# A change to a kernel

A Trainium2 kernel in Tile. Each change is traced through the code before it is run; then its result is given, and at the end why.

## The inputs

From the reference program:

~~~python
D_MODEL = 1024
BATCH = 1
SEQ = 2048
DEPTH = 1
N_Q_HEADS = 8
N_KV_HEADS = 2
HEAD_DIM = 64
WINDOW = 128
ATTN_BLOCK = WINDOW
ROPE_THETA = 10000.0
MLSTM_HEADS = 4
MLSTM_HEAD_DIM = 128
MLSTM_CHUNK = 64
CONV_WIDTH = 4
D_FF = -(-8 * D_MODEL // (3 * 256)) * 256
NORM_EPS = 1e-6
ATTN_Q_WIDTH = N_Q_HEADS * HEAD_DIM
ATTN_KV_WIDTH = N_KV_HEADS * HEAD_DIM
MLSTM_WIDTH = MLSTM_HEADS * MLSTM_HEAD_DIM
IN_SPLIT_SIZES = (ATTN_Q_WIDTH, ATTN_KV_WIDTH, ATTN_KV_WIDTH,
                  MLSTM_WIDTH, MLSTM_WIDTH, MLSTM_WIDTH, MLSTM_WIDTH,
                  MLSTM_HEADS, MLSTM_HEADS, D_MODEL, D_MODEL)
IN_WIDTH = sum(IN_SPLIT_SIZES)
kernel_name = 'hybrid_swa_sink_mlstm_gated_block'
~~~

The reference program's inputs, by name, type and shape:

~~~text
x: float32 [1, 2048, 1024]
c: float32 [1, 1024]
positions: int32 [1, 2048]
w_ada: float32 [1, 1024, 6144]
b_ada: float32 [1, 6144]
g_pre_mix: float32 [1, 1024]
g_post_mix: float32 [1, 1024]
w_in: float32 [1, 1024, 4872]
b_if: float32 [1, 8]
conv_w: float32 [1, 4, 1024]
conv_b: float32 [1, 1024]
attn_sinks: float32 [1, 8]
mlstm_norm_w: float32 [1, 512]
w_branch_attn: float32 [1, 512, 1024]
w_branch_mlstm: float32 [1, 512, 1024]
w_out: float32 [1, 1024, 1024]
g_pre_ffn: float32 [1, 1024]
g_post_ffn: float32 [1, 1024]
w_ffn_gate: float32 [1, 1024, 2816]
w_ffn_up: float32 [1, 1024, 2816]
w_ffn_down: float32 [1, 2816, 1024]
~~~

## The kernel

This version passes the check below. Parts that the changes do not touch are left out, as marked.

~~~python
import math
from contextlib import ExitStack
import numpy as np
import concourse.bass as bass
import concourse.tile as tile
from concourse import mybir
from concourse.masks import make_identity
F32 = mybir.dt.float32
F32R = mybir.dt.float32r
I32 = mybir.dt.int32
U32 = mybir.dt.uint32
AF = mybir.ActivationFunctionType
ALU = mybir.AluOpType
AX = mybir.AxisListType
PSUM = bass.MemoryType.PSUM
P = 128
S = 2048
D = 1024
KD = D // P
TB = 512
NT = TB // P
NBLK = S // TB
FF = 2816
NFF = FF // P
T2 = 1024
NP = NFF // 2
HQ, HKV, HD = 8, 2, 64
GQ = HQ // HKV
MH, MD = 4, 128
EPS = 1e-6
NEG = -1.0e30
L_X, L_HT = 16000.0, 1400.0
L_ROPE, L_ROPEK, L_QK, L_ATT2 = 5000.0, 2100.0, 1500.0, 3500.0
L_GATE, L_SCAN = 1800.0, 3000.0
L_SOFT, L_PT, L_PV = 8000.0, 1300.0, 1000.0
L_ML, L_KW, L_OUT, L_STATE = 3200.0, 2600.0, 1500.0, 1500.0
L_S, L_LN = 1800.0, 5000.0
ADA = [(0, 256, (0,)), (256, 256, ()), (512, 256, ()), (768, 256, ())]
ADA_AHEAD = (1, 3, 4)
C_Q, C_K, C_QM, C_KM, C_VM, C_OM, C_IF, C_GA, C_GM = 0, 512, 768, 1280, 1792, 2304, 2816, 2824, 3848
PI = math.pi
def _parts(value, bits):
    out, rest = [], value
    for b in bits:
        if b is None:
            out.append(float(np.float32(rest)))
            break
        e = math.floor(math.log2(abs(rest))) if rest else 0
        q = 2.0 ** (e - b + 1)
        part = math.floor(rest / q) * q
        out.append(part)
        rest -= part
    return out
def decoder_block(ctx: ExitStack, tc: tile.TileContext, a: dict, out: bass.AP, dbg=None):
    nc = tc.nc
    V, A, G, T = nc.vector, nc.scalar, nc.gpsimd, nc.tensor
# ... lines 57 to 59 left out
    const = ctx.enter_context(tc.tile_pool(name="const", bufs=1))
    const.tile([P, 8], F32, name="const_end")
    small = ctx.enter_context(tc.tile_pool(name="small", bufs=2))
    small.tile([P, 8], F32, name="small_end", bufs=1)
    wpool = ctx.enter_context(tc.tile_pool(name="wpool", bufs=2))
    hpool = ctx.enter_context(tc.tile_pool(name="hpool", bufs=1))
    bpool = ctx.enter_context(tc.tile_pool(name="bpool", bufs=9))
    ps_acc = ctx.enter_context(tc.tile_pool(name="ps_acc", bufs=4, space=PSUM))
    ps_mix = ctx.enter_context(tc.tile_pool(name="ps_mix", bufs=4, space=PSUM))
    mpool = p1.enter_context(tc.tile_pool(name="mpool", bufs=1))
    tpool = p1.enter_context(tc.tile_pool(name="tpool", bufs=1))
    opool = ctx.enter_context(tc.tile_pool(name="opool", bufs=1, side="right"))
    kvp = p1k.enter_context(tc.tile_pool(name="kvp", bufs=1, side="right"))
    uid = [0]
    def nm(s):
        uid[0] += 1
        return f"{s}{uid[0]}"
    def acc_tile():
        return ps_acc.tile([P, 512], F32, tag="acc", name=nm("acc"))
    def mix_tile():
        return ps_mix.tile([P, 512], F32, tag="mix", name=nm("mix"))
    def tx(shape, dtype=F32):
        return tpool.tile(shape, dtype, tag="tx", name=nm("tx"), bufs=6)
    def tm(shape, dtype=F32):
        return mpool.tile(shape, dtype, tag="tm", name=nm("tm"), bufs=9)
    def big(shape, dtype=F32):
        t = bpool.tile([P, 2048], dtype, tag="big", name=nm("big"))
        return t.rearrange("p (k c) -> p k c", k=shape[0])
    w_ada = a["w_ada"][0]
    def load_x(src, big, i):
        xb = big([2, D])
        nc.sync.dma_start(xb, src[i * 256:(i + 1) * 256, :].rearrange("(t p) c -> p t c", p=P))
        return xb
    def load_ada(c0, n):
        kn = 2048 // n
        raws = {0: [], 1: []}
        for k0 in range(0, KD, 4):
            for part in (0, 1):
                if k0 % kn == 0:
                    raws[part].append(big([kn, n]))
                nc.sync.dma_start(raws[part][-1][:, k0 % kn:k0 % kn + 4, :],
                                  w_ada[:, part * D + c0:part * D + c0 + n].rearrange("(p k) c -> p k c", k=KD)[:, k0:k0 + 4, :])
        return {part: [raws[part][k // kn][:, k % kn, :] for k in range(KD)] for part in (0, 1)}
# ... lines 103 to 119 left out
    c_sb = const.tile([P, KD], F32, name="c_sb")
    nc.sync.dma_start(c_sb, a["c"].rearrange("o (p k) -> (o p) k", k=KD))
    b_if = const.tile([P, 8], F32, name="b_if")
    nc.sync.dma_start(b_if, a["b_if"].to_broadcast([P, 8]))
    sinks = const.tile([P, HQ], F32, name="sinks")
    nc.sync.dma_start(sinks, a["attn_sinks"].to_broadcast([P, HQ]))
    ada_raws = {c0: load_ada(c0, n) for c0, n, _ in ADA[:ADA_AHEAD[0]]}
    ident = const.tile([P, P], F32, name="ident")
    make_identity(nc, ident)
    ones = const.tile([P, P], F32, name="ones")
    V.memset(ones, 1.0)
    m_prev = const.tile([P, P], F32, name="m_prev")
    G.affine_select(out=m_prev, in_=ones, pattern=[[1, P]], compare_op=ALU.is_gt, fill=0.0, base=0, channel_multiplier=-1)
    mt_cur = const.tile([P, P], F32, name="mt_cur")
    G.affine_select(out=mt_cur, in_=ones, pattern=[[1, P]], compare_op=ALU.is_ge, fill=0.0, base=0, channel_multiplier=-1)
    mt_prev = const.tile([P, P], F32, name="mt_prev")
    V.tensor_scalar(mt_prev, mt_cur, -1.0, 1.0, op0=ALU.mult, op1=ALU.add)
    cneg = const.tile([P, P], F32, name="cneg")
    V.tensor_scalar(cneg, mt_prev, NEG, None, op0=ALU.mult)
    negc = const.tile([P, P], F32, name="negc")
    G.memset(negc, NEG)
    nhalf = const.tile([P, 4], F32, name="nhalf")
    G.memset(nhalf, -0.5)
    half_pi = const.tile([P, 1], F32, name="half_pi")
    G.memset(half_pi, PI / 2)
    inv_freq = const.tile([P, HD // 2], F32, name="inv_freq")
# ... lines 146 to 148 left out
    cols = const.tile([P, P], F32, name="cols")
# ... lines 150 to 152 left out
    def col(name, i=0, n=1):
        return cols[:, off[name] + i:off[name] + i + n]
# ... lines 155 to 158 left out
    pos = const.tile([P, S // P], F32, name="pos")
    V.tensor_copy(pos, psp[:, :S // P])
    now = [0.0]
    streams = []
    def mm(o, lhsT, rhs, start, stop, resumed=False):
        n = int(np.prod(rhs.shape[1:]))
        now[0] += max(110.0, n * 0.422) if rhs.dtype == F32R else max(218.0, n * 1.7)
        return T.matmul(o, lhsT=lhsT, rhs=rhs, start=start, stop=stop, skip_group_check=resumed)
    def transpose(o, i):
        now[0] += 110.0
        k = i.shape[0]
        T.transpose(o, i, ident[:k, :k])
    def spawn(gen, delay=0.0):
        st = [now[0] + delay, gen, False, False]
        streams.append(st)
        return st
    def step(st):
        try:
            r = next(st[1])
            r, st[3] = r if isinstance(r, tuple) else (r, False)
            st[0] = now[0] + r
        except StopIteration:
            st[2] = True
            streams.remove(st)
    def tick(banks=True):
        while True:
            due = [st for st in streams if st[0] <= now[0] and (banks or not st[3])]
            if not due:
                return
            step(min(due, key=lambda st: st[0]))
    def finish(sts):
        for st in sts:
            while not st[2]:
                now[0] = max(now[0], min(q[0] for q in streams))
                tick()
    RAWC = KD * 264
    def raw_tile(shape):
        n = int(np.prod(shape))
        t = wpool.tile([P, RAWC], F32, tag="raw", name=nm("raw"))
        return t[:, :n].rearrange("p (k c) -> p k c", k=shape[0])
    def split_tile(name):
        return wpool.tile([P, 1024], F32R, tag="split", name=nm(name), bufs=4)
    def split(src, shape, pair_heads=False, eng=V):
        n = int(np.prod(shape))
        hi, lo = split_tile("whi"), split_tile("wlo")
# ... lines 204 to 216 left out
        def __init__(self, load):
            self.load, self.tile, self.left = load, None, 0
    class Piece:
        def __init__(self, raw, view, shape, mms, pair_heads=False):
            self.raw, self.view, self.shape, self.mms, self.pair_heads = raw, view, shape, mms, pair_heads
            self.wt = None
            raw.left += 1
    def mm3(ps, l, r, first, last):
        mm(ps, l[0], r[0], first, False)
        mm(ps, l[0], r[1], False, False)
        mm(ps, l[1], r[0], False, last)
    def raw_cols(w, nk, c0, n):
        def load():
            t = raw_tile([nk, n])
            nc.sync.dma_start(t, w[:, c0:c0 + n].rearrange("(k p) c -> p k c", p=P))
            return t
        return Raw(load)
    def raw_rows(w, k0, nk, c0):
        def load():
            t = raw_tile([nk, 512])
            nc.sync.dma_start(t, w[k0 * P:(k0 + nk) * P, c0:c0 + 512].rearrange("(k p) c -> p k c", p=P))
            return t
        return Raw(load)
    def feature_tile(raw, view, k, i, rhs, evac):
        def mms(wt):
            ps = acc_tile()
            for kk in range(k):
                mm3(ps, (wt[0][:, kk, :], wt[1][:, kk, :]), rhs(kk), kk == 0, kk == k - 1)
                yield
            evac(i, ps)
        return Piece(raw, view, [k, P], mms)
    def feature_tiles(w, k, c0, n, rhs, evac):
        for i0 in range(0, n, 2):
            raw = raw_cols(w, k, c0 + i0 * P, 2 * P)
            for j in range(2):
                yield feature_tile(raw, lambda t, j=j: t[:, :, j * P:(j + 1) * P], k, i0 + j, rhs, evac)
    def token_group(srcs, nk, n, lhs, evac, pair_heads=False, stagger=1):
        acc = []
        srcs = list(srcs)
        held = []
        def make(si, k0, kc):
            def mms(wt):
                if not acc:
                    acc.extend(acc_tile() for _ in range(NT))
                held.append((wt, k0, kc))
                if len(srcs) - stagger <= si < len(srcs) - 1:
                    return
                for t in range(NT):
                    for w_, k0_, kc_ in held:
                        for j in range(kc_):
                            kk = k0_ + j
                            mm3(acc[t][:, :n], lhs(kk, t), (w_[0][:, j, :], w_[1][:, j, :]), kk == 0, kk == nk - 1)
                            yield
                    if si == len(srcs) - 1:
                        evac(t, acc[t])
                held.clear()
            return mms
        for si, (raw, view, k0, kc) in enumerate(srcs):
            yield Piece(raw, view, [kc, n], make(si, k0, kc), pair_heads)
    def srcs_rows(w, nk, c0):
        for k0 in range(0, nk, 4):
            kn = min(4, nk - k0)
            raw = raw_rows(w, k0, kn, c0)
            for j in range(0, kn, 2):
                yield raw, (lambda t, j=j: t[:, j:j + 2, :]), k0 + j, 2
# ... lines 282 to 284 left out
        raws = []
# ... lines 286 to 288 left out
        nload = nsplit = 0
# ... lines 290 to 316 left out
    s1 = const.tile([P, KD], F32, name="s1")
    s2 = const.tile([P, KD], F32, name="s2")
    b1 = const.tile([P, 48], F32, name="b1")
    V.tensor_scalar(b1, cols[:, off["b_ada"]:off["b_ada"] + 48], 1.0, None, op0=ALU.add)
    sh1 = const.tile([P, KD], F32, name="sh1")
    sh2 = const.tile([P, KD], F32, name="sh2")
    gg_m = mpool.tile([P, D], F32, name="gg_m")
# ... lines 324 to 349 left out
    def ada_terms(acc, raw, k0, kn):
        for k in range(kn):
            c_ = c_sb[:, k0 + k:k0 + k + 1]
            if k0 + k == 0:
                V.tensor_scalar(acc, raw[:, k, :], c_, None, op0=ALU.mult)
            else:
                V.scalar_tensor_tensor(acc, raw[:, k, :], c_, acc, op0=ALU.mult, op1=ALU.add)
    def ada_first(c0, n, raws, on_pe):
        t0, nt = c0 // P, n // P
        acc = [tm([P, n]) for _ in range(2)]
        pt = mix_tile()
# ... lines 361 to 376 left out
    def ada_stream(parts, gap):
        for part, kind in parts:
            for ch in range(4):
                c0 = part * D + ch * 256
                acc = small.tile([P, 256], F32, tag="acc_ada", name=nm("acc_ada"), bufs=1)
# ... lines 382 to 393 left out
    def rsqrt_of_sumsq(ss, n, r=None):
        ms = small.tile([P, 4], F32, tag="ms", name=nm("ms"), bufs=4)
        V.tensor_scalar(ms[:, :n], ss, 1.0 / D, EPS, op0=ALU.mult, op1=ALU.add)
        if r is None:
            r = small.tile([P, 4], F32, tag="rs", name=nm("rs"), bufs=6)
        G.tensor_tensor(r[:, :n], ms[:, :n], nhalf[:, :n], op=ALU.pow)
        return r
    WHOLE = mybir.DependencyInfo(mybir.DependencyClass.Sync, mybir.DependencyReason.DATA)
    H = {}
    def hprep(key, src, big, s_c, sh_c, first=False):
        hi = hpool.tile([P, KD, TB], F32R, tag="hhi", name=nm("hhi"))
        lo = hpool.tile([P, KD, TB], F32R, tag="hlo", name=nm("hlo"))
# ... lines 406 to 408 left out
        for i in range(2):
            xb = xbs[i]
            ss = small.tile([P, 4], F32, tag="ss", name=nm("ss"), bufs=4)
# ... lines 412 to 433 left out
    rx = const.tile([P, S // P], F32, name="rx")
    def residual_out(nk, lhs, w, keep, resid, gg, dst, t0, late=None):
        st = {}
        def evac(hf, t, ps):
            if not st:
                st["ss"] = small.tile([P, 8], F32, tag="ss8", name=nm("ss8"), bufs=2)
# ... lines 440 to 455 left out
        def norm_and_add(t, y):
            ss = st["ss"]
            s = small.tile([P, 1], F32, tag="ss1", name=nm("ss1"), bufs=4)
            V.tensor_tensor(s, ss[:, t:t + 1], ss[:, 4 + t:5 + t], op=ALU.add)
            r = rsqrt_of_sumsq(s, 1)
            sx = small.tile([P, 2], F32, tag="sx", name=nm("sx"), bufs=4)
# ... lines 462 to 478 left out
    def load_rows(src):
        def rows(t, c):
            xr = unit() if "pool" in F else tx([P, 512])
            nc.sync.dma_start(xr, src[t * P:(t + 1) * P, c])
            return xr
        return rows
    x1 = [tc.dram_tile([TB, D], F32, name=f"x1_{b}") for b in range(NBLK)]
    def rope_tables(b):
        def t_():
            return tx([P, NT, 32])
# ... lines 489 to 491 left out
        MAG = 1.5 * 2.0 ** 23
        def rnd(dst, src, step, scale=None):
            if scale is None:
                V.tensor_scalar(dst, src, MAG * step, None, op0=ALU.add)
            else:
                V.tensor_scalar(dst, src, scale, MAG * step, op0=ALU.mult, op1=ALU.add)
            V.tensor_scalar(dst, dst, -MAG * step, None, op0=ALU.add)
        first = True
        for e in (20, 8):
            rnd(t1, y, 2.0 ** e)
# ... lines 502 to 515 left out
            V.scalar_tensor_tensor(fr, t1, fc * sc, fr, op0=ALU.mult, op1=ALU.add)
            first = False
        rnd(t1, fr, 1.0)
        V.tensor_tensor(fr, fr, t1, op=ALU.subtract)
        p1, p2, p3 = _parts(2.0 * PI, (12, 12, None))
        def reduce_(z):
            rnd(t1, z, 1.0, scale=1.0 / (2.0 * PI))
            for p_ in (p1, p2, p3):
                V.scalar_tensor_tensor(z, t1, -p_, z, op0=ALU.mult, op1=ALU.add)
# ... lines 525 to 530 left out
        sin = small.tile([P, NT, 32], F32, tag="sin", name=nm("sin"), bufs=1)
        cos = small.tile([P, NT, 32], F32, tag="cos", name=nm("cos"), bufs=1)
# ... lines 533 to 535 left out
    kth = kvp.tile([P, P + TB], F32R, name="kth")
    ktl = kvp.tile([P, P + TB], F32R, name="ktl")
    vat = kvp.tile([P, NT + 1, P], F32, name="vat")
    vmt = kvp.tile([P, NT, MH, MD + 1], F32, name="vmt")
    for t in range(NT):
        V.memset(vmt[:, t, :, MD:MD + 1], 1.0)
    hist = kvp.tile([P, 8, 3], F32, name="hist")
    V.memset(hist, 0.0)
    gt = kvp.tile([P, NT, 36], F32, name="gt")
    V.memset(gt, 0.0)
    rw = kvp.tile([68, TB], F32, name="rw")
    V.memset(rw, 0.0)
    mrow = kvp.tile([MH, TB + 1], F32, name="mrow")
    V.memset(mrow, 0.0)
    kvp.tile([P, 48], F32, name="kvp_end")
    C = {}
    def c_tile(n):
        C[n] = kvp.tile([P, MH, MD + 1], F32, tag="cst", name=nm("cst"), bufs=3)
        return C[n]
    hp0 = hprep(0, x_d[0:TB, :], big, s1, sh1, first=True)
    next(hp0)
    tables = {}
    def first_h(c0, n, on_pe):
        ada_first(c0, n, ada_raws[c0], on_pe)
        for _ in range(n // P):
            next(hp0)
    w_ba = a["w_branch_attn"][0]
    w_bm = a["w_branch_mlstm"][0]
    def block(b):
        R = {}
        def lhs_h(kk, t):
            return tuple(p_[:, kk, t * P:(t + 1) * P] for p_ in H[b])
        def rhs_h(kk):
            return tuple(p_[:, kk, :] for p_ in H[b])
        def big_of(key, dtype=F32):
            if key not in R:
                R[key] = big([4, TB], dtype)
            return R[key]
        def rope(ps, heads, t):
            sin, cos = tables[b]
            W = heads * HD
# ... lines 577 to 591 left out
        def q_stream(t, y):
            yield L_ROPE
            qth, qtl = big_of("qth", F32R), big_of("qtl", F32R)
            pt = mix_tile()
            for j in range(GQ):
                transpose(pt[:, j * P:(j + 1) * P], y[:, j * P:(j + 1) * P])
            pv = pt.rearrange("p (j t) -> p j t", j=GQ)
            hi = qth[:, :, t * P:(t + 1) * P]
            A.activation(hi, pv, AF.Copy, scale=HD ** -0.5)
            V.scalar_tensor_tensor(qtl[:, :, t * P:(t + 1) * P], pv, HD ** -0.5, hi.bitcast(F32), op0=ALU.mult, op1=ALU.subtract)
        R["qk"] = []
        def evac_q(t, ps):
            R["qk"].append(spawn(q_stream(t, rope(ps, HQ, t))))
        yield from token_group(srcs_rows(w_in, KD, C_Q), KD, 512, lhs_h, evac_q, pair_heads=True)
        def carry():
            if b > 0:
                V.tensor_copy(kth[:, :P], kth[:, TB:TB + P].bitcast(F32))
                V.tensor_copy(ktl[:, :P], ktl[:, TB:TB + P].bitcast(F32))
                V.tensor_copy(vat[:, 0, :], vat[:, NT, :])
        yield carry
        if b == 2:
            yield lambda: F.update(hc=spawn(h_combine(0, STAGED, 8500.0)))
        def load_kv():
            raw = raw_tile([KD, 264])
            nc.sync.dma_start(raw[:, :, :256], w_in[:, C_K:C_K + 256].rearrange("(k p) c -> p k c", p=P))
            nc.sync.dma_start(raw[:, :, 256:], w_in[:, C_IF:C_IF + 8].rearrange("(k p) c -> p k c", p=P))
            return raw
        def k_stream(t, y):
            yield L_ROPEK
            pt = mix_tile()
            transpose(pt[:, :P], y)
            hi = kth[:, (t + 1) * P:(t + 2) * P]
            A.copy(hi, pt[:, :P])
            V.tensor_tensor(ktl[:, (t + 1) * P:(t + 2) * P], pt[:, :P], hi.bitcast(F32), op=ALU.subtract)
        def evac_kv(t, ps):
            V.tensor_tensor(gt[:, t, 0:4], ps[:, 256:260], b_if[:, 0:4], op=ALU.add)
            V.tensor_tensor(gt[:, t, 32:36], ps[:, 260:264], b_if[:, 4:8], op=ALU.add)
            A.copy(vat[:, t + 1, :], ps[:, 128:256])
            R["qk"].append(spawn(k_stream(t, rope(ps, HKV, t))))
        raw_kv = Raw(load_kv)
        yield from token_group([(raw_kv, (lambda r, j=j: r[:, j:j + 2, :]), j, 2) for j in range(0, KD, 2)], KD, 264, lhs_h, evac_kv)
        def gates():
            fv = gt[:, :, 32:36]
            e_, u_, d_, l_, n_ = [small.tile([P, NT, 4], F32, tag=f"sp{i}", name=nm("sp"), bufs=1) for i in range(5)]
# ... lines 636 to 663 left out
            sm = small.tile([MH, 8], F32, tag="sm", name=nm("sm"), bufs=1)
# ... lines 665 to 670 left out
            mp = small.tile([P, MH, 8], F32, tag="mp", name=nm("mp"), bufs=1)
# ... lines 672 to 676 left out
            cl = small.tile([P, NT, 3, 4], F32, tag="cl", name=nm("cl"), bufs=1)
# ... lines 678 to 680 left out
            ex = small.tile([P, 3, NT, MH], F32, tag="ex", name=nm("ex"), bufs=1)
# ... lines 682 to 687 left out
        def attention(t):
            qth, qtl = R["qth"], R["qtl"]
            yah, yal = big_of("yah", F32R), big_of("yal", F32R)
            first = b == 0 and t == 0
            qs = slice(t * P, (t + 1) * P)
            k0 = P if first else 0
            ks = slice(t * P + k0, t * P + 2 * P)
            mx = small.tile([P, HQ], F32, tag="mx", name=nm("mx"))
            nm_ = small.tile([P, HQ], F32, tag="nmx", name=nm("nmx"))
            sums = small.tile([P, HQ], F32, tag="sums", name=nm("sums"))
            es = small.tile([P, HQ], F32, tag="es", name=nm("es"))
            banks = {}
            sc = {g: tm([P, GQ, P]) for g in range(2)}
            for jj in range(2):
                for g in range(2):
                    banks[g, jj] = mix_tile()
                for u in range(2):
                    j = 2 * jj + u
                    for lt, rt, st_, sp_ in ((qth, kth, True, False), (qth, ktl, False, False), (qtl, kth, False, True)):
                        for g in range(2):
                            pr = slice(g * 64, (g + 1) * 64)
# ... lines 709 to 734 left out
            for g in range(2):
                pt = mix_tile()
                for j in range(GQ):
                    transpose(pt[:, j * P:(j + 1) * P], sc[g][:, j, :])
                pc = tm([P, GQ, P])
                ptv = pt.rearrange("p (j q) -> p j q", j=GQ)
                masked = V.tensor_tensor(pc, ptv, mt_cur.unsqueeze(1).to_broadcast([P, GQ, P]), op=ALU.mult)
                pcs.append(pc)
                if not first:
                    pp = tm([P, GQ, P])
                    masked = V.tensor_tensor(pp, ptv, mt_prev.unsqueeze(1).to_broadcast([P, GQ, P]), op=ALU.mult)
# ... lines 746 to 748 left out
            for src_, tt, st_, sp_ in ((pcs, t + 1, True, first), (pps, t, False, True)):
                for g, p_ in enumerate(src_):
                    ins = mm(yps[g * 64:(g + 1) * 64, :], vat[:, tt, g * 64:(g + 1) * 64], p_.rearrange("p j q -> p (j q)"), st_, sp_)
                    if st_ and g == 0:
                        tc.add_manual_dep(ins.ins, masked.ins.name, WHOLE, reason="both heads' products together")
# ... lines 754 to 757 left out
        def attention_pair(ts):
            for t in ts:
                yield from attention(t)
                yield 500.0
        def stage2():
            finish(R["qk"])
            R["att"] = [spawn(attention_pair((0, 2)), L_QK), spawn(attention_pair((1, 3)), L_QK + L_ATT2)]
            R["gs"] = [spawn(gates(), L_QK)]
            if b == 0:
                R["ada_m"] = [spawn(ada_stream([(2, "gate")], 5000.0))]
        yield stage2
        def evac_v(t, ps):
            A.copy(vmt[:, t, :, :MD], ps.rearrange("p (h d) -> p h d", h=MH))
        yield from token_group(srcs_rows(w_in, KD, C_VM), KD, 512, lhs_h, evac_v)
        def evac_ga(i, ps):
            A.copy(big_of(("ga", i // 4))[:, i % 4, :], ps)
        yield from feature_tiles(w_in, KD, C_GA, KD, rhs_h, evac_ga)
        def evac_qk(i, ps):
# ... lines 776 to 786 left out
            V.scalar_tensor_tensor(dst, ac, 1.0 if i < 4 else MD ** -0.5, sg, op0=ALU.mult, op1=ALU.mult)
        yield lambda: finish(R["att"] + R["gs"])
        yield from feature_tiles(w_in, KD, C_QM, 8, rhs_h, evac_qk)
        def evac_o(i, ps):
            om = big_of("om")[:, i, :]
            A.activation(om, ps, AF.Sigmoid)
            V.tensor_scalar(om, om, col("norm_w", i), None, op0=ALU.mult)
        yield from feature_tiles(w_in, KD, C_OM, 4, rhs_h, evac_o)
        def chunk_state(c):
# ... lines 796 to 820 left out
            for hh in range(MH):
                mm(pcn[hh // 2][:, (hh % 2) * 129:(hh % 2) * 129 + 129], kw[:, hh, :], vmt[:, c, hh, :], True, True)
            for hh in range(MH):
                o = pcn[hh // 2][:, (hh % 2) * 129:(hh % 2) * 129 + 129]
# ... lines 825 to 828 left out
        def chunk_out(c):
# ... lines 830 to 836 left out
            for hh in range(MH):
                mm(pS[:, hh * P:(hh + 1) * P], km[:, hh, cs], qm[:, hh, cs], True, True)
            V.tensor_tensor(wd, pS.rearrange("p (h t) -> p h t", h=MH), wd, op=ALU.mult)
            yield L_S
            den = small.tile([P, MH], F32, tag="den", name=nm("den"))
            st = small.tile([P, MH, 6], F32, tag="st", name=nm("st"))
            mv = small.tile([P, MH, 2], F32, tag="mv", name=nm("mv"))
            vr = small.tile([P, MH], F32, tag="vr", name=nm("vr"))
            pn = [mix_tile() for _ in range(2)]
            for hh in range(MH):
                o = pn[hh // 2][:, (hh % 2) * 129:(hh % 2) * 129 + 129]
                if n_ > 0:
                    mm(o, qs_[:, hh, :], C[n_][:, hh, :], True, False)
                mm(o, wd[:, hh, :], vmt[:, c, hh, :], n_ == 0, True)
            for hh in range(MH):
                V.bn_stats(st[:, hh, :], pn[hh // 2][:, (hh % 2) * 129:(hh % 2) * 129 + P])
# ... lines 853 to 862 left out
            cf = small.tile([P, MH], F32, tag="cf", name=nm("cf"))
# ... lines 864 to 877 left out
        def mlstm():
            outs = []
            for c in range(NT):
                yield from chunk_state(c)
                outs.append(spawn(chunk_out(c), L_OUT))
                yield L_STATE
            R["outs"] = outs
        def stage4():
            for i in range(2):
                A.activation(R["ga", i], R["ga", i], AF.Sigmoid)
            R["ml"] = [spawn(mlstm(), L_ML)]
        yield stage4
        def branch_tiles(w, perm, rhs, evac):
            for i0 in range(0, KD, 4):
                def load(i0=i0):
                    raw = raw_tile([4, 512])
                    if perm:
                        for g in range(2):
                            nc.sync.dma_start(raw[g * 64:(g + 1) * 64],
                                              w[g * 256:(g + 1) * 256, i0 * P:i0 * P + 512].rearrange("(j d) c -> d j c", d=64))
                    else:
                        nc.sync.dma_start(raw, w[:, i0 * P:i0 * P + 512].rearrange("(k p) c -> p k c", p=P))
                    return raw
                raw = Raw(load)
                for i2 in range(0, 4, 2):
                    def mms(wt, i=i0 + i2):
                        hi, lo = rhs()
                        for j in range(2):
                            ps = acc_tile()
                            for kk in range(4):
                                mm3(ps, tuple(p_[:, kk, j * P:(j + 1) * P] for p_ in wt), (hi[:, kk, :], lo[:, kk, :]), kk == 0, kk == 3)
                                yield
                            evac(i + j, ps)
                    yield Piece(raw, (lambda t, i2=i2: t[:, :, i2 * P:(i2 + 2) * P]), [4, 256], mms)
        def evac_a(i, ps):
            g_ = R["ga", i // 4][:, i % 4, :]
            V.tensor_tensor(g_, ps, g_, op=ALU.mult)
        yield from branch_tiles(w_ba, True, lambda: (R["yah"], R["yal"]), evac_a)
        def evac_gm(i, ps):
            A.copy(big_of(("gm", i // 4))[:, i % 4, :], ps)
        yield from feature_tiles(w_in, KD, C_GM, KD, rhs_h, evac_gm)
        def stage5():
            finish(R["ml"])
            finish(R["outs"])
            if b + 1 == NBLK:
                finish(R_ada[1:])
                finish([F["hc"]])
                open_hc()
                for n_, i_ in (("11", 0), ("11", 1), ("21", 0), ("21", 1), ("T2", 0), ("T2", 1), ("T4", 0)):
                    fetch(n_, i_)
            for i in range(2):
                A.activation(R["gm", i], R["gm", i], AF.Sigmoid)
        yield stage5
        def evac_m(i, ps):
            g_ = R["gm", i // 4][:, i % 4, :]
            hi, lo = big_of(("mh", i // 4), F32R)[:, i % 4, :], big_of(("ml", i // 4), F32R)[:, i % 4, :]
            V.tensor_tensor(g_, ps, g_, op=ALU.mult)
            V.tensor_tensor(g_, g_, R["ga", i // 4][:, i % 4, :], op=ALU.add)
            A.copy(hi, g_)
            G.tensor_tensor(lo, g_, hi.bitcast(F32), op=ALU.subtract)
        yield from branch_tiles(w_bm, False, lambda: (R["ymh"], R["yml"]), evac_m)
        def stage6():
            if b == 0:
                finish(R["ada_m"])
                R_ada.append(spawn(ada_stream([(4, "scale"), (3, "shift")], 9000.0)))
            if b == 1:
                finish(R_ada)
                R_ada.append(spawn(ada_stream([(5, "gate")], 12000.0)))
            if b + 1 < NBLK:
                R["hp"] = spawn(hprep(b + 1, x_d[(b + 1) * TB:(b + 2) * TB, :], big, s1, sh1))
                tables[b + 1] = rope_tables(b + 1)
        yield stage6
        if b + 1 == NBLK:
            yield lambda: [fetch(n_, i_) for n_, i_ in (("T4", 1), ("T1", 0), ("T1", 1))]
        last = list(residual_out(KD, lambda kk, t: tuple(R[m, kk // 4][:, kk % 4, t * P:(t + 1) * P] for m in ("mh", "ml")),
                                 a["w_out"][0], big, load_rows(x_d[b * TB:(b + 1) * TB, :]), gg_m, x1[b], b * NT,
                                 F["rest"] if b + 1 == NBLK else None))
        yield from last[:-1]
        if b + 1 == NBLK:
            yield lambda: F["ahead"](2)
        yield last[-1]
        if b + 1 < NBLK:
            yield lambda: finish([R["hp"]])
    R_ada = []
    PROD = (("11", "11"), ("12", "21"), ("S2", "T2"), ("22", "T4"), ("S1", "T1"), ("S3", "T3"), ("S4", "22"))
    IN_X = (0, 2, 4, 6)
    wg, wu, wdn = a["w_ffn_gate"][0], a["w_ffn_up"][0], a["w_ffn_down"][0]
    NB2 = S // T2
    HC = {}
    F = {"rest": [], "loads": 0, "deep": False}
    as_d = [tc.dram_tile([P, 7, NP, TB], F32, name=f"as_d{i}") for i in range(NB2)]
    ws_d = tc.dram_tile([P, 4, NP, TB], F32, name="ws_d")
    def unit():
        return F["pool"].tile([P, TB], F32, tag="w", name=nm("w"), bufs=16)
    def quad(t):
        return t.rearrange("p (k c) -> p k c", k=4)
    def split_unit(src, hi=None, lo=None):
        if hi is None:
            t = split_tile("hl")
            hi, lo = t[:, :TB], t[:, TB:]
        v = (lambda t: quad(t)) if len(src.shape) == 3 else (lambda t: t)
        A.copy(v(hi), src)
        V.tensor_tensor(v(lo), src, v(hi).bitcast(F32), op=ALU.subtract)
        return hi, lo
    class Part:
        def __init__(self, raw, prep, mms, weave=False):
            self.raw, self.prep, self.mms, self.weave = raw, prep, mms, weave
            self.before = lambda: None
            raw.left += 1
    def run2(items):
        items = list(items)
        parts = [p for p in items if isinstance(p, Part)]
        raws = []
        for p in parts:
            if p.raw not in raws:
                raws.append(p.raw)
        nload = nprep = done = 0
        made = {}
        def advance(most=len(parts)):
            nonlocal nload, nprep
            while True:
                alive = sum(1 for r in raws[max(0, nload - 5):nload] if r.left)
                if nload < len(raws) and alive < (4 if F["deep"] else 2):
                    raws[nload].tile = raws[nload].load()
                    nload += 1
                    continue
                if nprep < most and nprep < done + parts[nprep].ahead and parts[nprep].raw.tile is not None:
                    p = parts[nprep]
                    made[nprep] = p.prep()
                    p.raw.left -= 1
                    nprep += 1
                    continue
                return
        yield advance
        for it in items:
            if not isinstance(it, Part):
                it()
                continue
            advance()
            it.before()
            for _ in it.mms(made.pop(done)):
                tick(it.weave)
            done += 1
            advance()
    NAMES = ("11", "21", "T2", "T4", "T1", "T3", "22")
    def open_hc():
        p1k.close()
        hcp = ctx.enter_context(tc.tile_pool(name="hcp", bufs=1, side="right", reuse_waits="tile"))
        for name, tag in (("11", "hhi"), ("21", "hlo")):
            t = hpool.tile([P, KD, TB], F32R, tag=tag, name=f"hc{name}")
            HC[name] = t[:, :4, :], t[:, 4:, :]
        t2h, t2l, t4h = [hcp.tile([P, 4, TB], F32R, name=f"hc{x}") for x in ("T2h", "T2l", "T4h")]
        hcp.tile([P, 8], F32, name="hc_end")
        HC["T2"] = t2h, t2l
        HC["T4"] = [t4h, None]
        HC["T1"], HC["T3"], HC["22"] = [None, None], [None, None], [None, None]
    def hc_part(name, i):
        if HC[name][i] is None:
            HC[name][i] = big([4, TB], F32R)
        return HC[name][i]
    hc_d = tc.dram_tile([P, len(NAMES), 2, 4, TB], F32, name="hc_d")
    def ob():
        return opool.tile([P, TB], F32, tag="ob", name=nm("ob"), bufs=5)
    def fetch(name, i):
        nc.sync.dma_start(hc_part(name, i).bitcast(F32), hc_d[:, NAMES.index(name), i])
    STAGED, PLACED = True, False
    def h_combine(b2, staged, gap):
        def put(name, k, v):
            if staged:
                t = opool.tile([P, 2, TB], F32R, tag="os", name=nm("os"), bufs=1)
                split_unit(v, t[:, 0, :], t[:, 1, :])
                nc.sync.dma_start(hc_d[:, NAMES.index(name), :, k, :], t.bitcast(F32))
            else:
                split_unit(v, hc_part(name, 0)[:, k, :], hc_part(name, 1)[:, k, :])
                F["put"].add((name, k))
        def load(k, half, i):
            t = ob()
            c0 = (k + 4 * half) * P
            x_ = t.rearrange("p (t c) -> p t c", t=4)
            nc.sync.dma_start(x_, x1[b2 * 2 + i][:, c0:c0 + P].rearrange("(t p) c -> p t c", p=P))
            return x_
        def scaled(x_, i):
            t0 = b2 * 8 + i * 4
            V.tensor_tensor(x_, x_, rx[:, t0:t0 + 4].unsqueeze(2).to_broadcast([P, 4, P]), op=ALU.mult)
        def turned(x_, k, half):
            kk = k + 4 * half
            ps = mix_tile()
            for t in range(4):
                transpose(ps[:, t * P:(t + 1) * P], x_[:, t, :])
            q = ob()
            A.activation(q, ps, AF.Identity, scale=s2[:, kk:kk + 1], bias=sh2[:, kk:kk + 1])
            return q
        QUADS = ((0, 0), (0, 1), (1, 0), (1, 1))
# ... lines 1071 to 1073 left out
        for k in range(4):
            q = {}
            for half, i in QUADS:
                scaled(x_, i)
                yield gap, True
                q[f"{half + 1}{i + 1}"] = turned(x_, k, half)
                if (half, i) != (1, 1):
# ... lines 1081 to 1105 left out
    def rest_of_hc():
        for n_, i_ in (("T3", 0), ("T3", 1), ("22", 0), ("22", 1)):
            fetch(n_, i_)
    def a_operands(raw):
        st = {}
        def q(kh, nh):
            return raw.tile[:, kh * 4:kh * 4 + 4, nh * P:(nh + 1) * P]
        def make(name):
            def prep():
                if name == "11":
                    src = q(0, 0)
                elif name == "12":
                    src = q(1, 0)
                elif name == "22":
                    src = q(1, 1)
                else:
                    if name == "S2":
                        st["S1"], st["S2"] = quad(unit()), quad(unit())
                        V.tensor_tensor(st["S1"], q(0, 1), q(1, 1), op=ALU.add)
                        V.tensor_tensor(st["S2"], st["S1"], q(0, 0), op=ALU.subtract)
                        t = st["S2"]
                    elif name == "S1":
                        t = st["S1"]
                    else:
                        t = q(0, 1) if name == "S3" else q(1, 0)
                        V.tensor_tensor(t, *((q(0, 0), t) if name == "S3" else (t, st["S2"])), op=ALU.subtract)
                    src = t
                return split_unit(src)
            return prep
        return [make(x) for x, _ in PROD]
    def pair_parts(w, p, done):
        raw = raw_cols2(w, p)
        R = {}
        def make(i, prep):
            B = PROD[i][1]
            def mms(wt):
                hi, lo = quad(wt[0]), quad(wt[1])
                if i in IN_X:
                    if i == 0:
                        R["X"] = acc_tile()
                    ps = R["X"]
                else:
                    ps = mix_tile()
                for kk in range(4):
                    l, r = (hi[:, kk, :], lo[:, kk, :]), tuple(t[:, kk, :] for t in HC[B])
                    mm(ps, l[0], r[0], kk == 0 and i in (0, 1, 3, 5), False, True)
                    mm(ps, l[0], r[1], False, False, True)
                    mm(ps, l[1], r[0], False, kk == 3, True)
                    yield
                combine(i, ps, R, unit, done)
            pt = Part(raw, prep, mms)
            pt.ahead = 4
            return pt
        for i, prep in enumerate(a_operands(raw)):
            yield make(i, prep)
    def combine(i, ps, R, new, done):
        if i == 0:
            R["P1"] = new()
            A.copy(R["P1"], ps)
        elif i == 1:
            V.tensor_tensor(R["P1"], ps, R["P1"], op=ALU.add)
            done("11", R["P1"], False)
        elif i == 2:
            R["U2"] = new()
            A.copy(R["U2"], ps)
        elif i == 3:
            V.tensor_tensor(R["U2"], ps, R["U2"], op=ALU.add)
        elif i == 4:
            R["U4"] = new()
            A.copy(R["U4"], ps)
        elif i == 5:
            V.tensor_tensor(R["U2"], ps, R["U2"], op=ALU.add)
            V.tensor_tensor(R["U4"], ps, R["U4"], op=ALU.add)
            done("21", R["U2"], False)
            done("22", R["U4"], False)
        else:
            done("12", ps, True)
    def raw2(shape):
        F["loads"] += 1
        return big(shape) if F["deep"] and F["loads"] % 2 else raw_tile(shape)
    def raw_cols2(w, p):
        def load():
            t = raw2([KD, 256])
            nc.sync.dma_start(t, w[:, p * 256:(p + 1) * 256].rearrange("(k p) c -> p k c", p=P))
            return t
        return Raw(load)
    def down_weights(p):
        st = {}
        def load():
            if not p:
                finish(F["rest"])
            st["raw"] = big([2, D])
            tc.keep_in_program_order(nc.sync.dma_start(st["raw"], wdn[p * 256:(p + 1) * 256, :].rearrange("(k p) c -> p k c", p=P)))
        def sums():
            q = {f"{k + 1}{h + 1}": st["raw"][:, k, h * TB:(h + 1) * TB] for k in range(2) for h in range(2)}
            for o, x, y in (("11", "12", "11"), ("12", "22", "12"), ("22", "22", "11"), ("21", "21", "22")):
                tc.keep_in_program_order(V.tensor_tensor(q[o], q[x], q[y], op=ALU.subtract))
            for i, n in enumerate(("11", "22", "12", "21")):
                nc.sync.dma_start(ws_d[:, i, p, :], q[n])
        return load, sums
    def gate_up(b2):
        late = None
        for p in range(NP):
            g = {}
            def done_g(qd, t, in_psum, g=g):
                g[qd] = unit()
                A.activation(g[qd], t, AF.Sigmoid)
                V.tensor_tensor(g[qd], t, g[qd], op=ALU.mult)
            def done_u(qd, t, in_psum, p=p, g=g):
                V.tensor_tensor(g[qd], t, g[qd], op=ALU.mult)
                names = {"11": "11", "12": "21", "21": "12", "22": "22"}
                F["a", names[qd]] = g[qd]
                if qd != "12":
                    nc.sync.dma_start(as_d[b2][:, IDX[names[qd]], p, :], g[qd])
                    return
                g["all"] = {n: F.pop(("a", n)) for n in ("11", "12", "21", "22")}
            def a_sums(p=p, g=g):
                a_ = g["all"]
                s1_, s2_, s4_ = unit(), unit(), unit()
                V.tensor_tensor(s1_, a_["21"], a_["22"], op=ALU.add)
                V.tensor_tensor(a_["21"], a_["11"], a_["21"], op=ALU.subtract)
                V.tensor_tensor(s2_, s1_, a_["11"], op=ALU.subtract)
                V.tensor_tensor(s4_, a_["12"], s2_, op=ALU.subtract)
                for n, t_ in (("S1", s1_), ("S3", a_["21"]), ("S2", s2_), ("S4", s4_)):
                    nc.sync.dma_start(as_d[b2][:, IDX[n], p, :], t_)
            gp, up = list(pair_parts(wg, p, done_g)), list(pair_parts(wu, p, done_u))
            if b2 and p == 0:
                for i, pt in enumerate(gp):
                    pt.before = lambda i=i: placed(PROD[i][1])
            load, sums = down_weights(p)
            yield from gp[:2]
            if late:
                yield late
            yield from gp[2:4]
            if b2 == 0:
                yield load
            yield from gp[4:] + up[:3]
            if b2 == 0:
                yield sums
                if p + 1 == NP:
                    yield lambda: F.update(deep=True)
            yield from up[3:]
            late = a_sums
        yield late
    IDX = {x: i for i, (x, _) in enumerate(PROD)}
    def down(b2):
        last = b2 + 1 == NB2
        R = [dict() for _ in range(NT)]
        Y = {}
        def load_ab(i, p0, n):
            def load():
                t = raw2([4, TB])
                nc.sync.dma_start(t[:, 0:n, :], as_d[b2][:, i, p0:p0 + n, :])
                bn = PROD[i][1]
                if bn[0] == "T":
                    nc.sync.dma_start(t[:, 2:2 + n, :], ws_d[:, int(bn[1]) - 1, p0:p0 + n, :])
                else:
                    kh, nh = int(bn[0]) - 1, int(bn[1]) - 1
                    nc.sync.dma_start(t[:, 2:2 + n, :], wdn[p0 * 256:(p0 + n) * 256, nh * TB:(nh + 1) * TB]
                                      .rearrange("(k h p) c -> h p k c", h=2, p=P)[kh])
                return t
            return Raw(load)
        ss = {}
        def done(t):
            def go(qd, y, in_psum):
                row, half = int(qd[0]) - 1, int(qd[1]) - 1
                tok = row * NT + t
                if tok not in ss:
                    ss[tok] = small.tile([P, 2], F32, tag="ss2", name=nm("ss2"), bufs=8)
                junk = unit()
                A.activation(junk, y, AF.Square, accum_out=ss[tok][:, half:half + 1])
                o = junk if in_psum else y
                V.tensor_tensor(o, y, F["gg"][:, half * TB:(half + 1) * TB], op=ALU.mult)
                Y[tok, half] = o
                if (tok, 1 - half) not in Y:
                    return
                s = small.tile([P, 1], F32, tag="ss1", name=nm("ss1"), bufs=4)
                V.tensor_tensor(s, ss[tok][:, 0:1], ss[tok][:, 1:2], op=ALU.add)
                r = rsqrt_of_sumsq(s, 1)
                blk, r0 = b2 * 2 + row, t * P
                for h2 in range(2):
                    c = slice(h2 * TB, (h2 + 1) * TB)
                    xr = unit()
                    nc.sync.dma_start(xr, x1[blk][r0:r0 + P, c])
                    V.scalar_tensor_tensor(xr, Y.pop((tok, h2)), r[:, 0:1], xr, op0=ALU.mult, op1=ALU.add)
                    nc.sync.dma_start(out[b2 * T2 + row * TB + r0:b2 * T2 + row * TB + r0 + P, c], xr)
            return go
        def make(raw, i, p, j):
            def prep():
                return split_unit(raw.tile[:, j, :]) + split_unit(raw.tile[:, 2 + j, :])
            def mms(ab):
                ah, al, bh, bl = ab
                if p == 0:
                    for t in range(NT):
                        if i == 0:
                            R[t]["X"] = acc_tile()
                        if i not in IN_X:
                            R[t]["Y"] = mix_tile()
                for t in range(NT):
                    ps = R[t]["X" if i in IN_X else "Y"]
                    c = slice(t * P, (t + 1) * P)
                    mm(ps, ah[:, c], bh, p == 0 and i in (0, 1, 3, 5), False, True)
                    mm(ps, ah[:, c], bl, False, False, True)
                    mm(ps, al[:, c], bh, False, p == NP - 1, True)
                    yield
                    if p == NP - 1:
                        combine(i, ps, R[t], unit, done(t))
            pt = Part(raw, prep, mms, weave=i in IN_X)
            pt.ahead = 2
            return pt
        if not last:
            def next_h():
                F["put"] = set()
                F["hp"] = spawn(h_combine(b2 + 1, PLACED, 3000.0))
            yield next_h
        for i in range(7):
            for p0 in range(0, NP, 2):
                n = min(2, NP - p0)
                raw = load_ab(i, p0, n)
                for j in range(n):
                    yield make(raw, i, p0 + j, j)
    def placed(name):
        st = F["hp"]
        while (name, 3) not in F["put"]:
            now[0] = max(now[0], st[0])
            step(st)
    def open_ffn():
        p1.close()
        F["pool"] = ctx.enter_context(tc.tile_pool(name="fpool", bufs=1, reuse_waits="tile"))
        unit()
        F["gg"] = F["pool"].tile([P, D], F32, name="gg_f")
        nc.sync.dma_start(F["gg"], gg_f_d)
        F["rest"] = [spawn(r, 1000.0 + i * 4000.0) for i, r in enumerate(F["rest"])]
    def program():
        for i, ch in enumerate(ADA):
            if i == 3:
                yield lambda: tables.update({0: rope_tables(0)})
            yield lambda ch=ch: first_h(*ch)
        for b in range(NBLK):
            yield from block(b)
    def program2():
        yield rest_of_hc
        for b2 in range(NB2):
            yield from gate_up(b2)
            yield from down(b2)
    second = run2(program2())
    F["ahead"] = next(second)
    run(program(), {i: lambda i=i: ada_raws.update({c0: load_ada(c0, n) for c0, n, _ in ADA[ADA_AHEAD[i - 1]:ADA_AHEAD[i]]}) for i in (1, 2)})
    open_ffn()
    for _ in second:
        pass
_INS = ["x", "c", "positions", "w_ada", "b_ada", "g_pre_mix", "g_post_mix", "w_in", "b_if", "conv_w", "conv_b",
        "attn_sinks", "mlstm_norm_w", "w_branch_attn", "w_branch_mlstm", "w_out", "g_pre_ffn", "g_post_ffn",
        "w_ffn_gate", "w_ffn_up", "w_ffn_down"]
def build(nc, aps, out):
    with tile.TileContext(nc, schedule_with_timeline_sim=True) as tc, ExitStack() as ctx:
        decoder_block(ctx, tc, aps, out[0])
def kernel(**inputs):
    import concourse.bacc as bacc
    from concourse.bass_utils import run_bass_kernel_spmd
    nc = bacc.Bacc("TRN2", target_bir_lowering=False, num_devices=1, dynamic_dma_scratch_size=1024)
    arrays, aps = {}, {}
    for name in _INS:
        arr = np.ascontiguousarray(inputs[name])
        arrays[f"in_{name}_dram"] = arr
        aps[name] = nc.dram_tensor(f"in_{name}_dram", arr.shape, mybir.dt.from_np(arr.dtype), kind="ExternalInput").ap()
    out = nc.dram_tensor("out_0_dram", (1, S, D), F32, kind="ExternalOutput").ap()
# ... lines 1373 to 1376 left out
~~~

## The check

Each version is built for the chip and then run in the instruction-level simulator with its race detector on. The run must end, and the outputs must be finite and agree with the reference within bounds. A version can fail by a data race, a semaphore race, a deadlock, NaN or inf, wrong values, a read of memory that it has not written, or a refusal by the build. The simulator fills memory that was never written with NaN and refuses most reads of bytes that still belong to an earlier tile. Tile gives a tile its slot at its first write; tiles of one tag take their slots in the order in which the code first writes them, while other ready work may be reordered; a deadlock over slots is found when the kernel is built.

## Change 1, to the kernel above

~~~diff
--- before.py
+++ after.py
@@ -964,7 +964,7 @@
     wg, wu, wdn = a["w_ffn_gate"][0], a["w_ffn_up"][0], a["w_ffn_down"][0]
     NB2 = S // T2
     HC = {}
-    F = {"rest": [], "loads": 0, "deep": False}
+    F = {"rest": [], "loads": 0, "deep": 2}
     as_d = [tc.dram_tile([P, 7, NP, TB], F32, name=f"as_d{i}") for i in range(NB2)]
     ws_d = tc.dram_tile([P, 4, NP, TB], F32, name="ws_d")
     def unit():
@@ -997,7 +997,7 @@
             nonlocal nload, nprep
             while True:
                 alive = sum(1 for r in raws[max(0, nload - 5):nload] if r.left)
-                if nload < len(raws) and alive < (4 if F["deep"] else 2):
+                if nload < len(raws) and alive < F["deep"]:
                     raws[nload].tile = raws[nload].load()
                     nload += 1
                     continue
@@ -1182,7 +1182,7 @@
             done("12", ps, True)
     def raw2(shape):
         F["loads"] += 1
-        return big(shape) if F["deep"] and F["loads"] % 2 else raw_tile(shape)
+        return big(shape) if F["deep"] > 2 and F["loads"] % (2 if F["deep"] == 4 else 3) == 1 else raw_tile(shape)
     def raw_cols2(w, p):
         def load():
             t = raw2([KD, 256])
@@ -1243,7 +1243,7 @@
             if b2 == 0:
                 yield sums
                 if p + 1 == NP:
-                    yield lambda: F.update(deep=True)
+                    yield lambda: F.update(deep=3)
             yield from up[3:]
             late = a_sums
         yield late
@@ -1290,8 +1290,15 @@
                     V.scalar_tensor_tensor(xr, Y.pop((tok, h2)), r[:, 0:1], xr, op0=ALU.mult, op1=ALU.add)
                     nc.sync.dma_start(out[b2 * T2 + row * TB + r0:b2 * T2 + row * TB + r0 + P, c], xr)
             return go
+        ahead = 4 if last else 3
+        made = [0]
         def make(raw, i, p, j):
+            roomy = made[0] % ahead in ((0, 2) if last else (0,))
+            made[0] += 1
             def prep():
+                if roomy:
+                    t = big([4, TB], F32R)
+                    return split_unit(raw.tile[:, j, :], t[:, 0, :], t[:, 1, :]) + split_unit(raw.tile[:, 2 + j, :], t[:, 2, :], t[:, 3, :])
                 return split_unit(raw.tile[:, j, :]) + split_unit(raw.tile[:, 2 + j, :])
             def mms(ab):
                 ah, al, bh, bl = ab
@@ -1311,7 +1318,7 @@
                     if p == NP - 1:
                         combine(i, ps, R[t], unit, done(t))
             pt = Part(raw, prep, mms, weave=i in IN_X)
-            pt.ahead = 2
+            pt.ahead = ahead
             return pt
         if not last:
             def next_h():
@@ -1324,6 +1331,8 @@
                 raw = load_ab(i, p0, n)
                 for j in range(n):
                     yield make(raw, i, p0 + j, j)
+        if not last:
+            yield lambda: F.update(deep=4)
     def placed(name):
         st = F["hp"]
         while (name, 3) not in F["put"]:
~~~

### Trace

1. The diff, hunk by hunk.
 - `F["deep"]` starts as 2 instead of False.
 - `advance` loads while `alive < F["deep"]`, replacing 4 or 2.
 - `raw2` uses tag "big" (bpool, 9 slots) when deep > 2 and `loads` leaves 1 modulo 3 (deep 3) or modulo 2 (deep 4); otherwise tag "raw" (2 slots).
 - The end of `gate_up(0)` sets deep=3.
 - `down` gets `ahead` 3 (first) or 4 (last), a counter `made`, and `roomy` parts whose four operand halves lie in one big [P,4,512] F32R tile instead of two "split" tiles (4 slots).
 - `pt.ahead = ahead`.
 - The end of `down(0)` sets deep=4.

2. Names and types. `roomy` is evaluated when `make` is called. `run2` does `list(items)`, so parts are made in part order. `made` and `ahead` are locals of `down`, distinct from the `made` of `run2` and from `F["ahead"]`. In the roomy branch `src` is `raw.tile[:, j, :]`, two-dimensional, so `v` is the identity. `A.copy(hi, src)` and the subtract with `hi.bitcast(F32)` each write 512 columns in SBUF. The two returned pairs concatenate to `ah, al, bh, bl`, as `mms` unpacks. Rows 0 to 3 are all written before the matmuls read them. The operand form matches the `split_tile` F32R halves.

3. Standing big tiles. `open_hc` leaves T4 low, T1 (2), T3 (2) and 22 (2) to `hc_part`: seven big slots. PLACED `h_combine` rewrites the same tiles, since `HC[name][i]` is no longer None. Two slots remain until `gate_up(1)` finishes with them.

4. Before the first flip. Deep 2 gives `alive < 2` and raw tiles, as False did. `gate_up(0)` has 11×2 = 22 loads and 154 parts (0 to 153). The flip comes after part 149, so done = 150. Preps reach 153 (153 < 150+4), and load 22 has no parts left. Loads 23 and 24 are alive, both raw, so `loads` = 24.

5. First load at deep 3. Is load 25 a third raw tile? 25 % 3 = 1, so it takes big. The last `down_weights` tile had its final readers emitted by `sums`, which precedes the flip. Big holds 7+1. Parts consume raws in order, so the alive loads are three consecutive ones: one big and two raw. Load 28, the next big one, is issued only after load 25 has `left` 0. This fits.

6. Roomy tiles in `down(0)`, parts 154 to 230, roomy at offsets 0, 3, 6 and so on. Part 154 is prepared at done = 152: big is 7 + load 25 + roomy = 9. Offset 3 (part 157) is prepared at done = 155, after the matmuls of 154. Any three consecutive parts hold one roomy and two others, which use 4 split tiles. A middle trip, done = 180 (offset 26): offsets 26, 27, 28 have only 27 roomy, again 4 splits and one big. At the start, done = 153 holds one split for 153 and two for 155. No excess.

7. End of `down(0)`. Part 231 (`gate_up(1)`, ahead 4) is prepared at done = 228. Part 228 has 2 splits, 229 (offset 75) is roomy, 230 has 2, and 231 adds 1, making five for four slots in code order. Is that a deadlock? The slot is given at the first write, and other ready work may be scheduled before it. The copy for 231 waits for the matmuls of 228. Those need only operands already prepared, PSUM tiles and the evacuations of earlier groups, with no later split tile. No cycle. At done = 230 the count is 2+1+1+1 = 5, and the same argument holds with 230 as the part that frees slots.

8. Second flip. `down(0)` makes 7×6 = 42 loads, numbers 23 to 64. At done = 231, loads 65 (65 % 3 = 2, raw), 66 (0, raw) and 67 (1, big) are alive. Deep 4 admits load 68, even and so raw: a third raw tile over two slots. It waits for load 65, released after the prep of part 237, emitted later. Those preps need split tiles freed by the matmuls of 231 to 233. Those matmuls need HC tiles that `placed` forces to be emitted, whose loads use `ob` tiles. None of this needs a later raw tile, so the order within the tag makes no cycle, and independent sync DMAs may be scheduled before load 68. Load 69 is big and comes after 65 is consumed: big is 7+67+69 = 9, roomy 229 being finished. From there four consecutive loads split two and two.

9. Into `down(1)`, parts 385 to 461, loads 87 to 128, roomy at offsets 0 and 2 of every four. Part 385 is prepared at done = 382. T4 had its last read at part 381 (`i` = 3), so six HC tiles + two big loads + one roomy = 9. Part 387 is prepared at done = 384, after T1 (part 382) and T3 (part 383). Splits at done = 383: 383 and 384 one each, 386 two, total 4. Afterwards four consecutive parts hold two roomy and two others: 4 splits, and 2+2 big. The last part, 461 (offset 76), is roomy and fits.

10. DRAM reads ahead. Does an early `load_ab` read `as_d` before it is written in code? Load 25 reads "11" for p 4 and 5, written long before. The load with p0 = 10 in `down(0)` is number 28, after load 25 is consumed, hence after part 148 wrote p = 10. In `down(1)` it is 92, after 87 and 88 are consumed, past part 379. S2, S1, S3 and S4 of p = 10 are written by the closing `yield late`, and their loads follow once parts of the down phase have been prepared. `ws_d` was filled by all eleven `sums`, the last before the flip.

11. Other resources. PSUM allocation, start flags and bank use in `mms` are unchanged. `unit` tiles are not taken by the prep in `down`. The first S2 prep of `gate_up(1)`, part 233, still falls at done = 230. Pool sizes do not grow. The omitted parts of `run` and `h_combine` cannot be checked for other uses of `deep`; no printed line shows one.

12. Weighing. The riskiest accesses are load 68 and the split for part 231, which exceed their slots in code order. Both wait only on work that needs no later tile of that tag, by first-write slot assignment. The big count peaks at exactly 9, closed by one big load in any three at deep 3 and by the release of T4 before part 385. Arithmetic is unchanged. The forecast is a pass, with slot deadlock the residual risk.

Verdict before the run: it passes the check (chance of passing: 85 in 100).

### Result

The version passed the check. It also gave the right result on a Trainium2 chip.

## Why change 1 passed

A near version deadlocked:

~~~text
DeadlockException: Deadlock detected!
Tile raw3042_18106 (needed by I-18107, InstDMACopy from kernel.py::1189) is waiting for a slot of tag 'raw' of pool 'wpool' (bufs=2); all of that tag's slots are held by raw2990_17877, raw3030_18019.
Tile big3039_18083 (needed by I-18084, InstTensorCopy from kernel.py::979) is waiting for a slot of tag 'big' of pool 'bpool' (bufs=9); all of that tag's slots are held by big2229_12751, big2230_12753, big2231_12755, big2269_13028, big2270_13030, big2271_13032, big2272_13034, big3025_17990, big3038_18068.
[cut]
~~~

From that version to this one:

~~~diff
--- before.py
+++ after.py
@@ -1332,6 +1332,6 @@
                 for j in range(n):
                     yield make(raw, i, p0 + j, j)
-            if i == 5 and not last:
-                yield lambda: F.update(deep=4)
+        if not last:
+            yield lambda: F.update(deep=4)
     def placed(name):
         st = F["hp"]
~~~

The risk lies in `down(0)`. Seven "big" slots stand for `h_combine` operands, so `bufs=9` leaves two. There `F.update(deep=3)` and `F["loads"] % 3 == 1` allow one big load among three alive, and `ahead` of 3 allows one roomy tile: 7+1+1 = 9. The line that keeps this is `F.update(deep=4)` placed after the whole `for i in range(7)` loop.

The near version set deep 4 after `i == 5`, with parts 220 to 230 still to run. Odd loads then became big. Recounted, loads 63 and 65 (likely big3025 and big3038) fill the last two slots, and big3039, waiting at `A.copy(v(hi), src)`, is likely the roomy tile of part 226. Load 63 is freed only after part 229 is prepared; 229 is roomy as well, and its big tile comes after that of 226. Load 65 is freed only by `gate_up(1)`. The raw tag is stuck on the same part: raw3042 (likely load 66, from `raw_cols2`) needs load 62, whose parts are 226 and 227.

The deciding rule, from the check's text and the message: a tag's tiles are first written in code order, and a tile waits until one of its `bufs` slots is released. The near version gave no program.

The trace in hindsight. The forecast was right. Steps 5, 6 and 8 decide it: one big load in three, one roomy tile in three, and "roomy 229 being finished" before load 69. The counts recompute, and the seven standing slots of step 3 fit the seven older tiles in the message. Step 12 ranks load 68 and the split for part 231 as riskiest; the near run shows that the big tag was the closer limit, and that one big load in three guards it only while deep stays 3 through `down(0)`. The pass settles that neither load 68 nor the split for part 231 deadlocks. Step 11 leaves the unprinted parts of `run` and `h_combine` open on other uses of `deep`; the pass shows no harm from them.

To carry over. When a change raises prefetch depth by a flag and also puts prepared operands in the same slot tag, count standing tiles, alive loads and prepared tiles at the part where the flag flips. Then check whether freeing a load needs a later tile of that tag.
